# A change to a kernel

A Trainium2 kernel in Tile. Each change is traced through the code before it is run; then its result is given, and at the end why.

## The inputs

From the reference program:

~~~python
D_MODEL = 2048
BATCH = 1
SEQ = 256
DEPTH = 1
PLE_DIM = 256
R_HEADS = 16
R_HEAD = 64
R_WIDTH = R_HEADS * R_HEAD
DECAY_LORA = 64
AAA_LORA = 64
GATE_LORA = 160
R_GN_EPS = 64e-5
RWKV_COLS = 3 * R_WIDTH + DECAY_LORA + AAA_LORA + GATE_LORA
M_HEADS = 8
M_QK = 64
M_V = 128
M_WIDTH = M_HEADS * M_V
CONV_K = 4
CHUNK = 128
M_NORM_EPS = 1e-6
MLSTM_COLS = 2 * M_HEADS * M_QK + 2 * M_WIDTH + 2 * M_HEADS
GATE_COLS = 2 * D_MODEL
IN_COLS = RWKV_COLS + MLSTM_COLS + GATE_COLS
N_GROUPS = 4
EXPERTS_PER_GROUP = 8
N_EXPERTS = N_GROUPS * EXPERTS_PER_GROUP
TOP_K = 2
D_EXPERT = 512
MOE_BLOCK = 128
LN_EPS = 1e-5
ALPHA = (2 * DEPTH) ** 0.25
BETA = (8 * DEPTH) ** -0.25
kernel_name = 'hybrid_rwkv7_mlstm_hmoe_block'
F32 = jnp.float32
~~~

The reference program's inputs, by name, type and shape:

~~~text
x: float32 [1, 256, 2048]
p: float32 [1, 1, 256, 256]
w_in: float32 [1, 2048, 10544]
mu_shift: float32 [1, 3360]
w0: float32 [1, 1024]
w_w2: float32 [1, 64, 1024]
a0: float32 [1, 1024]
w_a2: float32 [1, 64, 1024]
w_g2: float32 [1, 160, 1024]
k_k: float32 [1, 1024]
k_a: float32 [1, 1024]
r_k: float32 [1, 16, 64]
lnx_w: float32 [1, 1024]
lnx_b: float32 [1, 1024]
conv_w: float32 [1, 4, 1024]
conv_b: float32 [1, 1024]
i_bias: float32 [1, 8]
f_bias: float32 [1, 8]
mh_w: float32 [1, 1024]
b_gate: float32 [1, 4096]
w_br: float32 [1, 1024, 2048]
w_bm: float32 [1, 1024, 2048]
w_out: float32 [1, 2048, 2048]
ln1_w: float32 [1, 2048]
ln1_b: float32 [1, 2048]
w_rg: float32 [1, 2048, 4]
b_rg: float32 [1, 4]
w_re: float32 [1, 2048, 32]
b_re: float32 [1, 32]
w_gate: float32 [1, 32, 2048, 512]
w_up: float32 [1, 32, 2048, 512]
w_down: float32 [1, 32, 512, 2048]
w_pg: float32 [1, 2048, 2048]
w_ple: float32 [1, 256, 2048]
ln2_w: float32 [1, 2048]
ln2_b: float32 [1, 2048]
~~~

## The kernel

This version passes the check below. Parts that the changes do not touch are left out, as marked.

~~~python
import math
from collections import deque
from contextlib import ExitStack, nullcontext
import numpy as np
import concourse.bass as bass
import concourse.tile as tile
from concourse import mybir
from concourse._compat import with_exitstack
FT = mybir.dt.float32
FR = mybir.dt.float32r
I32 = mybir.dt.int32
AF = mybir.ActivationFunctionType
# ... lines 13 to 16 left out
T = 256
NE = 32
# ... lines 19 to 28 left out
_CST = {}
_n = 0
for _name, _w in (("ident", 128), ("tris", 128), ("tri", 128), ("blk", 128), ("ones", 128),
                  ("io32", 32), ("eye32", 32), ("eye64", 64), ("nm1", 64), ("lv", 320), ("room", 64),
                  ("row4", 2), ("tile", 1), ("m64", 128)):
    _CST[_name] = _n
    _n += _w
NCST = _n
def _constants():
# ... lines 38 to 40 left out
    def put(name, a):
        c[:, _CST[name]:_CST[name] + a.shape[1]] = a
    put("ident", p == j)
    put("tri", p <= j)
    put("tris", p < j)
# ... lines 46 to 53 left out
    put("eye32", p % 32 == np.arange(32)[None, :])
# ... lines 55 to 57 left out
    return c
def _selectors():
    s = np.zeros((128, 8, 128), np.float32)
    for h in range(8):
        s[h::64, h, :] = 1.0
    return s.reshape(128, 1024)
PG_AT = (3, 4, 5, 7, 8, 11, 12, 14, 15, 16)
RANK = [0, 1, 22, 25, 15, 16, 10, 9, 12, 5, 17, 11, 7, 8, 20, 19, 13, 3, 18, 14, 2, 26, 23, 6, 28, 4, 27, 21, 29, 24,
        30, 31]
N_32, N_64, N_96 = 17, 9, 7
NPG = 206
AHEAD, FAR = 4, 10
SPARE = 12
# ... lines 71 to 77 stand in the diff
Y_BA = 3
Y_END = (2, 2, 2, 1, 1, 1, 1, 1, 1, 1, 3, 1, 1, 1, 1, 1, 1)
Y_PRO = (1, 1, 1, 2, 1, 1, 2, 2, 1, 1, 1, 1, 1, 2, 1, 2)
ORDER = (("m", 0, 0, 1, 2), ("m", 1, 2), ("g", 0), ("m", 1, 0, 1), ("g", 1, 2, 3, 4), ("m", 2, 2, 0, 1), ("g", 5, 6),
         ("m", 3, 2), ("m", 3, 0, 1), ("g", 7, 8, 9, 10, 11, 12, 13, 14, 15))
def _carve(t, off, *dims, p0=0, p1=128):
    n = int(np.prod(dims))
    ap = t[p0:p1, off:off + n]
    if len(dims) > 1:
        names = "abcde"[:len(dims)]
        ap = ap.rearrange("p (%s) -> p %s" % (" ".join(names), " ".join(names)),
                          **{m: d for m, d in zip(names, dims)})
    return ap
@with_exitstack
def hybrid_block(ctx: ExitStack, tc: tile.TileContext, xt, xp, vec, cst, sel8, rows, ln1c, pt, w_lora, w_rkv, w_qk,
# ... lines 93 to 95 left out
    mm = pe.matmul
    sb = ctx.enter_context(tc.tile_pool(name="sb", bufs=1))
# ... lines 98 to 107 left out
    B = [big(i, FR if i in (2, 7, 8, 9, 11) else FT) for i in range(12)]
    M = sb.tile([128, 1024], FT, name="M")
    C = sb.tile([128, NCST - 128], FT, name="C")
# ... lines 111 to 116 left out
    def cst_(name, w=None, o=0):
        return C[:, _CST[name] + o:_CST[name] + o + (w or 128)]
    def v_(name, i):
        return V[:, _VEC[name] + i:_VEC[name] + i + 1]
    ident = cst_("ident")
# ... lines 122 to 136 left out
    lwt = _carve(M, 0, 512)
    lg1t = _carve(M, 512, 128)
    zl = _carve(M, 768, 256)
# ... lines 140 to 156 left out
    def issue(n, q_=sp):
        while state["dma"] < min(n, len(loads)):
            i = state["dma"]
            ncol, src = loads[i]
            dst = wraw[i % 4][:, :src.shape[1] * ncol].rearrange("p (k n) -> p k n", n=ncol)
            q_.dma_start(dst, src)
# ... lines 163 to 168 left out
        slots.append(tuple(_carve(t, o, 512) for t, o in at_))
        fits.append(ok)
        used.append(since)
    def split(n, now):
        while state["split"] < min(n, len(subs)):
# ... lines 174 to 184 left out
            src, (h, l) = wraw[d % 4][:, second * w:second * w + w], (a[:, :w] for a in slots[s_])
            act.activation(h, src, AF.Copy)
            dve.tensor_tensor(l, src, h.bitcast(FT), op=OP.subtract)
# ... lines 188 to 228 left out
    def run(hi):
        i = state["sub"]
        while i < len(subs) and subs[i][0] < hi:
# ... lines 232 to 242 left out
            first, last = k == 0, k + (2 if kind == "T" else 1) == nk
# ... lines 244 to 250 left out
            else:
                x = mv(k)
                mh, ml = x[:, 0], x[:, 1]
                def block(tb, mh=mh, ml=ml, h=h, l=l, first=first, last=last, o=pt_):
                    o, ts_ = o[:, tb, :], slice(tb * 128, tb * 128 + 128)
                    mm(o, mh[:, ts_], h, start=first, stop=False)
# ... lines 257 to 285 left out
    mid = _carve(K1, 3352, 8, 1)
# ... lines 287 to 300 left out
    sets = [{n: _carve(*h[n], *d) for n, d in dims.items()} for h in (homes_a, homes_b)]
# ... lines 302 to 306 left out
    def total(p_, dst=None):
        dst = tmp[0] if dst is None else dst
        n = dst.shape[1]
        act.activation(dst, p_[:, :n, 256:], AF.Copy)
        dve.tensor_tensor(dst, dst, p_[:, :n, :256], op=OP.add)
        return dst
    def total_slow(p_, dst=None):
        dst = tmp[0] if dst is None else dst
        n = dst.shape[1]
        act.activation(dst, p_[:, :n, 256:], AF.Copy)
        yield
        dve.tensor_tensor(dst, dst, p_[:, :n, :256], op=OP.add)
        yield
        return dst
    def shift_mix(dst, src, mu, omu):
        act.activation(dst, src, AF.Identity, bias=0.0, scale=omu)
        dve.scalar_tensor_tensor(dst[:, 1:], src[:, :255], mu, dst[:, 1:], op0=OP.mult, op1=OP.add)
    def shift_chunks(dst, src, mu, omu):
        s = src.rearrange("p (j n) -> p j n", n=64)
        act.activation(dst, s, AF.Identity, bias=0.0, scale=omu)
# ... lines 327 to 330 left out
    def evac_lora(u):
        def f(p_):
            if u == 0:
                t = total(p_)
# ... lines 335 to 338 left out
            total(p_, igfg[:, None, :])
# ... lines 340 to 346 left out
    def evac_mixed(g, w):
        name, lock, old = (("mu_r", "zr", g - 1), ("mu_k", "zr", g - 1), ("mu_v", "zv", g - 2))[w]
        dst = (zr, zk, zv[:, g % 2])[w]
        def f(p_):
            t = yield from total_slow(p_)
# ... lines 352 to 362 left out
    half = (slice(0, 64), slice(64, 128))
# ... lines 364 to 366 left out
    quarter = lambda p_, o=0: p_[:, o:o + 256].rearrange("p (j n) -> p j n", n=64)
    def opening(g):
        zvg = zv[:, g % 2]
        PR, bon, scal, BA, Tm, PT, vN, QK = (sets[g % 2][n] for n in ("PR", "bon", "scal", "BA", "Tm", "PT", "vN", "QK"))
        gg = [sets[g % 2]["gg%d" % c] for c in range(2)]
# ... lines 372 to 390 left out
        mm(pn, cst_("blk"), ss.rearrange("p c t -> p (c t)"), start=True, stop=True)
# ... lines 392 to 397 left out
        for c in range(2):
            act.activation(gg[c], pg[c][:, :256], AF.Copy)
# ... lines 400 to 402 left out
        dve.tensor_copy(mid, cs[:, :, 32:33])
        yield Y_PRO[3]
        act.activation(ss.rearrange("p c t -> p (c t)"), pn, AF.Sqrt)
        dve.tensor_tensor(cs, cs, mid.to_broadcast([128, 8, 65]), op=OP.subtract)
# ... lines 407 to 448 left out
        act.activation(vN.rearrange("p j n -> p (j n)"), pv, AF.Copy)
        for w, a in ((0, Q), (1, Kp)):
# ... lines 451 to 453 left out
            act.activation(QK[:, w].rearrange("p j n -> p (j n)"), pq[:, :384], AF.Copy)
        pb = bank()
        mm(pb, cst_("blk"), zr.rearrange("p c t -> p (c t)"), start=True, stop=True)
# ... lines 457 to 460 left out
        for tb in range(2):
            for i in range(2):
                j = 2 * tb + i
                for w, a in enumerate((Kp, Q)):
                    o = 256 * i + 128 * w
                    for c, q in quads:
                        mm(pBs[tb][q][half[c], o:o + 128].rearrange("p (w t) -> p w t", w=2), a[half[q], j, c, :],
                           PR[half[q], j, :, c, :], start=True, stop=True)
# ... lines 469 to 475 left out
        dve.tensor_tensor(G, BA[:, :, :, 2, :].rearrange("p q j n -> p j q n"),
                          cst_("nm1", 64)[:, None, None, :].to_broadcast([128, 4, 2, 64]), op=OP.mult)
        gf = G.rearrange("p j q n -> p (j q) n")
        dve.tensor_tensor(gf, gf, bc(cst_("eye64", 64), 8), op=OP.add)
# ... lines 480 to 483 left out
    def cross(s):
        for q in range(2):
            pool.tensor_copy(Gx[s][half[q]], Gd[s][half[1 - q], :, q])
    def closing(a, b):
        ends = [ending(g) for g in (a, b)]
        for k in range(11):
            X = bank(), bank()
            up, last = (sets[(k + i) % 2] for i in range(2))
            if k:
                for j in range(4):
                    for c, q in quads:
                        G = Gd[(k + 1) % 2][half[q], j, q, :] if c == q else Gx[(k + 1) % 2][half[q], j, :]
                        mm(X[q][half[c], 256 + 64 * j:320 + 64 * j], G, M1[half[q], c, j, :], start=True, stop=True)
            if k < 10:
                Tm, BA, Xs, vN = (up[n] for n in ("Tm", "BA", "Xs", "vN"))
                for j in range(4):
                    for c, q in quads:
                        mm(X[c][half[q], 64 * j:64 * j + 64], BA[half[c], q, j, 2, :], Tm[half[c], j, q, :], start=True,
                           stop=True)
                if k < 2:
                    px = bank()
                    for q in range(2):
                        for j in range(4):
                            for c in range(2):
                                o = 256 * q + 64 * j
                                mm(px[half[c], o:o + 64], BA[half[c], q, j, 0, :], vN[half[c], j, half[q]], start=True,
                                   stop=True)
                if k in (2, 3):
                    PR, PT, pp = up["PR"], up["PT"], bank()
# ... lines 513 to 515 left out
                    act.activation(PT.rearrange("p j n -> p (j n)"), pp[:, :384], AF.Copy)
                for c in range(2):
                    act.activation(M1[:, c], quarter(X[c]), AF.Copy, scale=-1.0)
                if k < 2:
                    act.activation(Xs.rearrange("p q j n -> p (q j n)"), px, AF.Copy)
            if k:
                Tm, lv = last["Tm"], bc(cst_("lv", 64, (k - 1) // 2 * 64).bitcast(I32), 4)
# ... lines 523 to 541 left out
    def ending(g):
        PR, bon, yN, ysq, Sj, IE, scal, mean, rstd, BA, Tm, UW, Xs, PT, vN, QK = (sets[g % 2][n] for n in (
            "PR", "bon", "yN", "ysq", "Sj", "IE", "scal", "mean", "rstd", "BA", "Tm", "UW", "Xs", "PT", "vN", "QK"))
        wait = iter(Y_END)
        P = (bank(), bank())
        for q in range(2):
            for j in range(4):
                for c in range(2):
                    mm(P[q][half[c], 64 * j:64 * j + 64], Tm[half[c], j, q, :], BA[half[c], q, j, 3, :], start=True,
                       stop=True)
            for j in range(3):
                for c in range(2):
                    o = 256 + 64 * j
                    mm(P[q][half[c], o:o + 64], Tm[half[c], j, q, :], QK[half[c], 0, j, half[q]], start=True,
                       stop=True)
        act.activation(UW[:, 0], P[0][:, :448], AF.Copy, scale=-1.0)
# ... lines 558 to 560 left out
        for j in range(3):
            for w in range(2):
                for c, q in quads:
                    o = 256 + 64 * j
                    lhs, rhs = ((QK[half[c], 1, j, half[q]], vN[half[c], j, half[q]]) if w == 0 else
                                (UW[half[c], q, o:o + 64], Xs[half[c], q, j, :]))
                    mm(P[c][half[q], 64 * j:64 * j + 64], lhs, rhs, start=w == 0, stop=w == 1)
        for j in (1, 2):
            for c, q in quads:
                o = 320 + 64 * j
                mm(P[c][half[q], o:o + 64], PT[half[c], j - 1, half[q]], UW[half[c], q, 256 + 64 * j:320 + 64 * j],
                   start=True, stop=True)
        for j in (1, 2, 3):
            for c, q in quads:
                o = 128 + 64 * j
                mm(P[c][half[q], o:o + 64], PT[half[c], j - 1, half[q]], UW[half[c], q, 64 * j:64 * j + 64],
# ... lines 577 to 580 left out
        for c in range(2):
            dve.tensor_tensor(IE[:, c], P[c][:, 384:].rearrange("p (j n) -> p j n", n=64),
                              bc(cst_("eye64", 64), 2), op=OP.add)
# ... lines 584 to 588 left out
        pick_I = lambda p_, j: [mm(p_[q][half[q], 256 + 64 * c:320 + 64 * c], IE[half[q], c, j - 1, :],
                                   Sj[half[q], c, j - 1, :], start=True, stop=True) for c in range(2) for q in range(2)]
        pick_I((P[0], P[0]), 1)
        for j in range(4):
            for w in range(2):
                for c, q in quads:
                    lhs, rhs = ((BA[half[c], q, j, 1, :], vN[half[c], j, half[q]]) if w == 0 else
                                (UW[half[c], q, 64 * j:64 * j + 64], Xs[half[c], q, j, :]))
                    mm(P[q][half[c ^ q], 64 * j:64 * j + 64], lhs, rhs, start=w == 0, stop=w == 1)
# ... lines 598 to 600 left out
        for q in range(2):
            act.activation(yN[:, :, q], quarter(P[q]), AF.Copy)
# ... lines 603 to 605 left out
        pick_y = lambda j: [mm(P[q][half[c ^ q], 64 * j - 64:64 * j], PR[half[q], j, 1, c, :], Sj[half[q], c, j - 1, :],
# ... lines 607 to 609 left out
        for c, q in quads:
            n = half[q]
# ... lines 612 to 634 left out
        py = bank()
# ... lines 636 to 639 left out
        for c, q in quads:
            act.activation(yT[half[q], c].rearrange("p (j n) -> p j n", j=4), pyc[half[q], c ^ q], AF.Identity,
                           scale=v_("lnx_w", 2 * g + c)[half[q]], bias=v_("lnx_b", 2 * g + c)[half[q]])
# ... lines 643 to 646 left out
        for c in range(2):
            dve.tensor_tensor(yT[:, c], yT[:, c], sets[g % 2]["gg%d" % c], op=OP.mult)
        yield next(wait)
        hi, lo_ = (yr[:, 2 * g:2 * g + 2, n] for n in range(2))
        act.activation(hi, yT, AF.Copy)
# ... lines 652 to 683 left out
    def evac_qk(u):
        w = u // 2
        dst = (qT, kT)[w]
        def f(p_):
            t = yield from total_slow(p_)
            while free["end"] < 3:
                yield
            for c in range(2):
                src, i = t[:, c], 2 * u + c
                d = dst[:, i % 4]
                act.activation(d, src, AF.Identity, scale=v_("cw3", i), bias=v_("conv_b", i))
                for j in range(1, 4):
                    if j == 2:
                        yield
                    dve.scalar_tensor_tensor(d[:, j:], src[:, :256 - j], v_("cw%d" % (3 - j), i), d[:, j:],
# ... lines 699 to 707 left out
    def evac_mv(w):
        def f(p_):
            while free["end"] < 3:
                yield
            for tb in range(2):
                act.activation(vm_[:, tb, 4 * w:4 * w + 4, :128], p_[:, tb].rearrange("p (h n) -> p h n", h=4),
                               AF.Copy)
# ... lines 715 to 720 left out
    def evac_o(u):
        def f(p_):
            while free["end"] < 3:
                yield
            t = yield from total_slow(p_, so[:, 2 * u:2 * u + 2])
# ... lines 726 to 730 left out
    def mlstm():
# ... lines 732 to 753 left out
        mm(pa[:, :8], cst_("tri"), lt1[:, 0], start=True, stop=True)
        mm(pa[:, 8:16], cst_("ones"), lt1[:, 0], start=True, stop=False)
        mm(pa[:, 8:16], cst_("tri"), lt1[:, 1], start=False, stop=True)
# ... lines 757 to 785 left out
        def masked(p):
            ed = ew[p % 2].rearrange("p i (a b) -> p i a b", b=128)[:, :, ::2, :]
            dve.tensor_tensor(ed, ed, cst_("tri")[:, None, None, :].to_broadcast([128, 2, 2, 128]), op=OP.mult)
# ... lines 789 to 812 left out
        def copy_out(p):
            for i, h in heads(p):
                for tb in range(2):
                    act.activation(hN[:, tb, h, :], pair(p, i)[:, tb, :128], AF.Copy, scale=den[:, i, tb:tb + 1])
# ... lines 817 to 862 left out
        for h2 in range(5):
# ... lines 864 to 882 left out
            act.activation(hi, yTm, AF.Copy)
            dve.tensor_tensor(lo_, yTm, hi.bitcast(FT), op=OP.subtract)
            yield 2
    def evac_gate(u):
        def f(p_):
            if u == 8:
                B[11] = big(11)
                gates.append(_carve(B[11], 0, 16, 256))
                homes.extend([(B[11], 2048, 2048), (C, _CST["eye64"], 512), (C, _CST["tri"], 256), (B[11], 512, 512)])
            t = yield from total_slow(p_, gates[u // 8][:, 2 * u % 16:2 * u % 16 + 2])
# ... lines 893 to 898 left out
    def evac_br(u):
        def f(p_):
            gt, t = gates[0][:, 2 * u:2 * u + 2], (yield from total_slow(p_))
            dve.scalar_tensor_tensor(gt, gt, 1.0, t, op0=OP.add, op1=OP.mult)
        return f
    def evac_bm(u):
        def f(p_):
            if u == 0:
                mix.extend(_carve(big(i, FR), 0, 8, 2, 256) for i in (4, 5))
                tmp[0] = M.rearrange("p (a t) -> p a t", t=256)[:, 0::3]
            t = yield from total_slow(p_)
# ... lines 910 to 915 left out
            act.activation(hi, gr, AF.Copy, scale=0.5)
# ... lines 917 to 930 left out
    def add_rows(u, tb, p_):
        x1, = xa
        o = slice(512 * u, 512 * u + 512)
        dve.scalar_tensor_tensor(x1[:, tb, o], x1[:, tb, o], ALPHA, p_[:, tb], op0=OP.mult, op1=OP.add)
    def so_far():
        cmb = _carve(rw, 612, 512)
        act.activation(cmb, held[0], AF.Copy)
        plg.append(bank2())
        for tb in range(2):
            for i, (o, n) in enumerate(((0, 32), (32, 4))):
                mm(plg[0][:, tb, o:o + n], cmb[:, 256 * i + 128 * tb:256 * i + 128 * tb + 128],
                   cst_("eye32", n, 32 - n), start=i == 0, stop=False)
    def close(p_, blocks):
        x1, = xa
        def turn_rows(tb):
# ... lines 946 to 948 left out
            act.activation(xrT()[:, 4:, tb * 128:tb * 128 + 128], pz.rearrange("p (k t) -> p k t", k=4), AF.Copy)
# ... lines 950 to 954 left out
        add_rows(3, 0, p_)
# ... lines 956 to 961 left out
        add_rows(3, 1, p_)
# ... lines 963 to 966 left out
    def evac_out(u):
        def f(p_):
# ... lines 969 to 971 left out
            for tb in range(2):
                add_rows(u, tb, p_)
# ... lines 974 to 977 left out
            for half in range(2):
                pz, k0 = held[1 + (2 * u + half) % 3], 4 * u + 2 * half
# ... lines 980 to 983 left out
                act.activation(fl(xrT()[:, k0 % 8:k0 % 8 + 2]), pz, AF.Copy)
# ... lines 985 to 991 left out
    def place(i):
        if wg_[i] is None:
            wg_[i] = big(i)
        return wg_[i]
    QS = (2, 1, 0, 3)
    seq = []
    for e in (*range(NE - 2), NE - 1):
        seq += [("gu", e, q) for q in QS]
        seq += [("pg", PG_AT.index(e), 0)] if e in PG_AT else []
        seq += [("dn", e, 0), ("dn", e, 1)]
    parts = ("gu", 0, 3)
# ... lines 1003 to 1016 left out
    idle, at = deque((9, 0, 1, 2, 3, 10, 4, 6, 5, 7)), {}
    sp_count = {}
    def load(key, n, x=None, q_=None):
        kind, e, q = key
        w, sp = place(n), q_ or nc.sync
        of = lambda a, i: a[e, i] if x is None else a[bass.ds(x, 1), i].rearrange("o p f -> (o p) f")
        if kind == "pg":
            sp.dma_start(w[:, :18 * NPG], w_pg[e])
        elif kind == "gu":
# ... lines 1026 to 1030 left out
    def fetch(n=99):
        n = min(n, len(idle), len(seq) - len(at))
        while n:
            keys, e = [], seq[len(at)][1]
            kind = seq[len(at)][0]
# ... lines 1036 to 1039 left out
            while n and len(at) < len(seq) and (seq[len(at)][0] == "pg") == (kind == "pg") and seq[len(at)][1] == e:
                key = seq[len(at)]
                at[key] = idle.popleft()
                keys.append(key)
                n -= 1
            with tc.If(sp_count[e][0] > 0) if cond else nullcontext():
                for key in keys:
                    load(key, at[key], sp_count[e][1] if cond else None)
    def refill(keys, last=False):
        if keys:
            was = dict(at), tuple(idle), dict(sp_count)
            release(*keys)
            fetch()
            if not last:
                for d, o in ((at, was[0]), (sp_count, was[2])):
# ... lines 1055 to 1060 left out
    def release(*keys):
        idle.extend(at[key] for key in keys)
# ... lines 1063 to 1095 left out
    at_step[next(i for i, (u, k, _) in enumerate(subs) if u == len(units) - 2 and k == 8)] = lambda: fetch(1)
    second = [u for u, (_, _, _, _, f) in enumerate(units) if f.__qualname__.split(".")[-3] == "evac_gate"][8]
    x_left = next(i for i, (u, k, _) in enumerate(subs) if u == n_in - 1 and k == 8)
# ... lines 1099 to 1101 left out
    ones_0, warm_0 = _carve(M, 768, 128), bank()
# ... lines 1103 to 1105 left out
    for i in range(FILL.get(0, 0)):
# ... lines 1107 to 1118 left out
    def part_x(k0, n=4):
        s, d = slice(k0, k0 + n), xm[k0 // 8][:, k0 % 8:k0 % 8 + n]
        act.activation(d[:, :, 0], xraw[:, s], AF.Copy)
        dve.tensor_tensor(d[:, :, 1], xraw[:, s], d[:, :, 0].bitcast(FT), op=OP.subtract)
    def small():
        act.dma_start(C, cst[:, :NCST - 128])
# ... lines 1125 to 1139 left out
    for s_ in sets:
# ... lines 1141 to 1147 left out
    ptT = _carve(M, 256, 2, 256)
# ... lines 1149 to 1158 left out
    def fold_sums():
        pz = bank()
        mm(pz[:, :36], cst_("ones"), wsum, start=True, stop=True)
        mm(pz[:, 64:100], cst_("ones"), bsum, start=True, stop=True)
        dve.tensor_copy(wsum, pz[:, :36])
        dve.tensor_tensor(brt, brt, pz[:, 64:100], op=OP.add)
        dve.tensor_tensor(bsum[:, :32], cst_("io32", 32), cst_("eye32", 32), op=OP.mult)
        dve.tensor_reduce(ec, bsum[:, :32], axis=AX.X, op=OP.add)
    below = _carve(V, 0, 8, 8)
    def put_below():
        io = cst_("io32", 8)
# ... lines 1170 to 1184 left out
    lgt = _carve(M, 0, 2, 36)
# ... lines 1186 to 1203 left out
    def turn_all():
        for k0 in range(0, 16, 2):
# ... lines 1206 to 1210 left out
            for j in range(2):
                src, w, b = pt_[:, j * 256:j * 256 + 256], lnc[:, 0, k0 + j:k0 + j + 1], lnc[:, 1, k0 + j:k0 + j + 1]
                if j:
                    dve.tensor_scalar(x1T[0][:, k0 + j], src, w, b, op0=OP.mult, op1=OP.add)
                else:
                    act.activation(x1T[0][:, k0 + j], src, AF.Identity, scale=w, bias=b)
        for k0 in range(0, 16, 4):
            for tb in range(2):
# ... lines 1219 to 1221 left out
                src = pt_.rearrange("t (k p) -> t k p", k=4)
                dst = acc[:, tb].rearrange("t (p k) -> t k p", k=16)[:, k0:k0 + 4, :]
                dve.scalar_tensor_tensor(dst, src, ALPHA, dst, op0=OP.mult, op1=OP.add)
    def ple(u):
        n = min(NPG, D - NPG * u)
        o = slice(NPG * u, NPG * u + n)
        w, wp = (_carve(place(at["pg", u, 0]), *a) for a in ((0, 16, NPG), (16 * NPG, 2, NPG)))
# ... lines 1229 to 1243 left out
        sg = _carve(flat(xgo[0]), 0, 2, NPG)[:, :, :n]
# ... lines 1245 to 1248 left out
    def rt(*dims):
        n = int(np.prod(dims))
        a = _carve(M, ro[0], *dims)
        ro[0] += n
        return a
    def better(src, n, count_):
        t = _carve(M, 136 - n, 2, n, n)
        dve.tensor_tensor(t, src[:, :, None, :].to_broadcast([128, 2, n, n]),
                          src[:, :, :, None].to_broadcast([128, 2, n, n]), op=OP.subtract)
# ... lines 1258 to 1262 left out
    lp, le = _carve(M, 72, 2, 4, 8), rt(2, 8)
# ... lines 1264 to 1278 left out
    for i in range(SPARE):
        mm(spare[:, :128], ident, cst_("ones"), start=True, stop=True)
    prk, pct = bank(), bank()
    fe = lambda a, tb: a[:, tb].rearrange("p g e -> p (g e)")
    mm(prk[:, :64], cst_("tris"), msel.rearrange("p s g e -> p (s g e)"), start=True, stop=False)
    mm(prk[:, 32:64], cst_("ones"), fe(msel, 0), start=False, stop=True)
    mm(pct[:, :32], cst_("ones"), fe(msel, 0), start=True, stop=False)
    mm(pct[:, :32], cst_("ones"), fe(msel, 1), start=False, stop=True)
# ... lines 1287 to 1290 left out
    hot0 = _carve(M, 0, 2, 128).rearrange("p s (e n) -> p s e n", e=4)
    def hot_first(e):
        dve.tensor_tensor(hot0[:, :, 2 + e], rnk.rearrange("p s g e -> p s (g e)")[:, :, e:e + 1].to_broadcast([128, 2, 32]),
                          cst_("io32", 32)[:, None, :].to_broadcast([128, 2, 32]), op=OP.is_equal)
# ... lines 1295 to 1325 left out
    turned, one = _carve(rq, 768, 512, p1=32), _carve(st, 160, 32)
# ... lines 1327 to 1329 left out
    def diagonal(dst, a):
        dve.tensor_tensor(kt, a, cst_("eye32", 32), op=OP.mult)
        dve.tensor_reduce(dst, kt, axis=AX.X, op=OP.add)
    def ranks():
        dve.scalar_tensor_tensor(key, counts, 64.0, cst_("io32", 32), op0=OP.mult, op1=OP.subtract)
# ... lines 1335 to 1337 left out
        dve.tensor_scalar(kt[:, :2], cst_("io32", 2), 0.0, 4.0e6, op0=OP.mult, op1=OP.add)
# ... lines 1339 to 1342 left out
        dve.tensor_scalar(key[:, :2], cst_("io32", 2), -1.0, 6.0e4, op0=OP.mult, op1=OP.add)
# ... lines 1344 to 1346 left out
        dve.tensor_scalar(perm, cst_("io32", 32), 1.0e4, rc, op0=OP.add, op1=OP.is_equal)
# ... lines 1348 to 1357 left out
    def sort_rows():
        pz = bank()
        for w, a in enumerate((rnk, wts)):
            for tb in range(2):
                pe.transpose(pz[:32, (2 * w + tb) * 128:(2 * w + tb) * 128 + 128], fe(a, tb), ident)
        act.activation(turned, pz[:32, :], AF.Copy)
    def sort():
        po = bank()
        for i in range(4):
            mm(po[:, 32 * i:32 * i + 32], turned[:, 128 * i:128 * i + 128], perm[:32], start=True, stop=True)
        for a, o in ((rnk, 0), (wts, 64)):
            dve.tensor_copy(a.rearrange("p s g e -> p (s g e)"), po[:, o:o + 64])
    xg = [_carve(B[11], 512 * n, 16, 32) for n in range(2)]
    yo_ = _carve(B[11], 1024, 512)
    SWT = _carve(B[11], 1792, 256)
    yq = _carve(B[11], 2048, 2048)
# ... lines 1374 to 1383 stand in the diff
        return OH[g % 2].rearrange("p s (e n) -> p s e n", e=4)
    def steps(g):
        return [(j, 4 * g - 2 + j) for j in range(4) if g or j > 1]
    def column(a, e):
        return a.rearrange("p s g e -> p s (g e)")[:, :, col(e)]
    def hot_quad(g):
# ... lines 1390 to 1397 stand in the diff
        for k in range(4):
            for j in range(4):
                o = (piece(4 * k + j, w).rearrange("p (a f) -> p a f", a=2) if ("gu", e, q) == parts else
# ... lines 1401 to 1406 stand in the diff
        dve.scalar_tensor_tensor(dst, dst, half, pu[:, 128:256], op0=OP.mult, op1=OP.mult)
    def turn_h(h, ph=None):
        ph = bank() if ph is None else ph
        pe.transpose(ph[:, :128], h, ident)
        act.activation(h, ph[:, :128], AF.Copy)
        return h
    def down(e, hT_, pd=None, cs=range(4), on=False):
        pd = bank() if pd is None else pd
        for c in cs:
            w = _carve(place(at["dn", e, c // 2]), 0, 2, 2048)
            for j in range(4):
                mm(pd[32 * j:32 * j + 32, :], hT_[:, 32 * c:32 * c + 32], w[:, c % 2, 512 * j:512 * j + 512],
                   start=c == 0 and not on, stop=c == 3)
        return pd
    def weigh_group(g):
        for j, e in steps(g):
            dve.tensor_tensor(hots(g)[:, :, j], hots(g)[:, :, j],
# ... lines 1424 to 1427 left out
        act.activation(SWT, pw[:, :256], AF.Copy)
    def scatter(p0=0, p1=128, fresh=False):
        for j in range(4):
            o = slice(512 * j, 512 * j + 512)
            for tb in range(2):
                pz = bank()
                mm(pz, SWT[p0:p1, tb * 128:tb * 128 + 128], yq[p0:p1, o], start=True, stop=True)
                if fresh:
                    dve.tensor_copy(acc[:, tb, o], pz)
                else:
                    dve.tensor_tensor(acc[:, tb, o], acc[:, tb, o], pz, op=OP.add)
    def hot(dst, e, base, n):
        dve.tensor_scalar(rsh, column(rnk, e), float(-base), None, op0=OP.add)
        for tb in range(2):
# ... lines 1442 to 1448 stand in the diff
        for tb in range(2):
# ... lines 1450 to 1455 stand in the diff
    def turned_to(dst, pz, i=slice(0, 4)):
        n = i.stop - i.start
        w, b = (lnc[:, m].rearrange("p (j i) -> p i j", i=4)[:, i, :, None].to_broadcast([128, n, 4, 32])
                for m in range(2))
        d = dst.rearrange("p (j i) s -> p i j s", i=4)[:, i]
        dve.tensor_tensor(d, pz.rearrange("p (i j s) -> p i j s", i=4, s=32)[:, i], w, op=OP.mult)
        dve.tensor_tensor(d, d, b, op=OP.add)
    def turn(yo, dst):
        pz = bank()
        for i in range(4):
            pe.transpose(pz[:, 128 * i:128 * i + 128], yo[:, 128 * i:128 * i + 128], ident)
        turned_to(dst, pz)
    def first_rows(dst):
        oh, rk = hots(0)[:, :, 2], ranks()
        o = lambda i, j=0: slice(512 * j + 128 * i, 512 * j + 128 * i + 128)
        def picked(i):
            pz = bank()
            for tb in range(2):
                for j in range(4):
                    mm(pz[32 * j:32 * j + 32, o(i)], oh[:, tb, :], x1[:, tb, o(i, j)], start=tb == 0, stop=tb == 1)
            act.activation(yo_[:, o(i)], pz[:, o(i)], AF.Copy)
        def laid(i):
            pt_ = bank()
            pe.transpose(pt_[:, o(i)], yo_[:, o(i)], ident)
            turned_to(dst, pt_, slice(i, i + 1))
        next(rk)
        picked(QS[0])
        picked(QS[1])
        laid(QS[0])
        for n in range(4):
            if n < 2:
                picked(QS[n + 2])
            if n < 3:
                laid(QS[n + 1])
# ... lines 1490 to 1494 left out
    def gather_over(e, base, dst):
        hot(OHo, e, base, 1)
        turn(pick(OHo), dst)
    def filling(e, pu):
        for i in range(FILL.get(e, 0)):
            mm(pu[:32, 384:385], cst_("ones", 32)[:32], cst_("ones", 1)[:32], start=True, stop=True)
    def hot_over(e, base, r, at=512):
        oh = _carve(r, at, 2, 128)
        hot(oh, e, base, 4)
        return oh.bitcast(FT)
    def turn_over(e, oh, ws, pw=None):
        pw = bank() if pw is None else pw
        for tb in range(2):
            pe.transpose(pw[:, tb * 128:tb * 128 + 128], oh[:, tb], ident)
        for tb in range(2):
            mm(pw[:, 256:257], oh[:, tb], column(wts, e)[:, tb:tb + 1], start=tb == 0, stop=tb == 1)
        dve.tensor_copy(ws, pw[:, 256:257])
        return pw
    def put_over(pw, r):
        act.activation(_carve(r, 1024, 256), pw[:, :256], AF.Copy)
    def weights_over(e, base, r):
        put_over(turn_over(e, hot_over(e, base, r), wsl), r)
    def split_over(pd, ws, yh, yl):
        act.activation(yh, pd, AF.Copy, scale=ws)
        dve.scalar_tensor_tensor(yl, pd, ws, yh.bitcast(FT), op0=OP.mult, op1=OP.subtract)
    def scatter_over(pd, r, zs, ws=wsl, *more):
        sets = [(_carve(r, 1024, 256), _carve(r, 0, 512), _carve(r, 512, 512)), *more]
        if pd is not None:
            split_over(pd, ws, *sets[0][1:])
        steps_ = [(o, y) for o, *ys in sets for y in ys]
        for tb in range(2):
            pz = [bank() if z is None else z for z in zs[4 * tb:4 * tb + 4]]
            for i, (oht, y) in enumerate(steps_):
                for j, z in enumerate(pz):
                    q = slice(32 * j, 32 * j + 32)
                    mm(z, oht[q, tb * 128:tb * 128 + 128], y[q], start=i == 0, stop=i == len(steps_) - 1)
            for j, z in enumerate(pz):
                o = slice(512 * j, 512 * j + 512)
                dve.tensor_tensor(acc[:, tb, o], acc[:, tb, o], z, op=OP.add)
    def rest(e, c, base, n, x):
        if base < T:
            with tc.If(c > base):
                gather_over(e, base, xgo[0])
                pu = bank()
                for q in QS:
                    at["gu", e, q] = n
                    load(("gu", e, q), n, x)
                    up_part(e, q, xgo[0], pu[:, :256])
                glu(pu, hbo[0])
                r, pd = passing(FR), bank2()[:, 0]
                turn_h(hbo[0])
                for q in range(2):
                    at["dn", e, q] = n
                    load(("dn", e, q), n, x)
                    down(e, hbo[0], pd, range(2 * q, 2 * q + 2))
# ... lines 1550 to 1558 left out
    lr = flat(xgo[0])
    lj = _carve(yq, 512, 2, 512)
    same = flat(xgo[1])[:, :128]
    statz = _carve(flat(xgo[1]), 128, 2, 4, 6)
    oh_l = OH[0]
    ar = _carve(M, 256, 512)
    wrow, idx = V1[:, 3:4], V1[:, 4:5].bitcast(I32)
    mvj, dj, sj, mrow, rrow, stj = V1[:, 5:7], V1[:, 7:8], V1[:, 8:9], V1[:, 9:10], V1[:, 10:11], V1[:, 11:17]
    def last_ready():
# ... lines 1568 to 1570 left out
        dve.tensor_copy(same.rearrange("p (j n) -> p j n", j=4),
                        cst_("eye32", 32)[:, None, :].to_broadcast([128, 4, 32]))
    def spread_rows(ln2):
        r = passing(FR)
        rh, rl, sel = _carve(r, 0, 512), _carve(r, 512, 512), _carve(r, 1024, 2, 128)
        act.activation(rh, lr, AF.Copy)
        dve.tensor_tensor(rl, lr, rh.bitcast(FT), op=OP.subtract)
        dve.tensor_copy(sel, cst_("eye32", 2)[:, :, None].to_broadcast([128, 2, 128]))
        for j in range(4):
            n = slice(32 * j, 32 * j + 2)
            for i in range(2):
# ... lines 1582 to 1584 left out
                act.activation(ln2[:, i, 512 * j:512 * j + 512], pz, AF.Copy)
    s1z, s2z, piv, dz = (_carve(M, o, n) for o, n in ((256, 4), (260, 4), (264, 1), (265, 1)))
    def last_scatter(junk):
        for j in range(4):
            o = slice(512 * j, 512 * j + 512)
            for tb in (1, 0):
# ... lines 1591 to 1595 left out
                else:
                    act.activation(junk[:, o], z, AF.Copy, accum_out=s1z[:, j:j + 1])
                    if j == 0:
                        act.activation(piv, s1z[:, :1], AF.Copy, scale=-1.0 / 512)
# ... lines 1600 to 1608 left out
    def norm_all(ln2, ob, summed=False):
# ... lines 1610 to 1622 left out
        for tb in range(2):
            for u in range(4):
# ... lines 1625 to 1627 left out
                if 4 * tb + u in LN2_POOL:
                    act.activation(z, z, AF.Copy, scale=mv[:, tb, 1:2])
# ... lines 1630 to 1635 left out
    def rows_ready():
# ... lines 1637 to 1639 left out
        for tb in range(2):
            mm(pw[:, 1:2], oh_l[:, tb, :], cst_("row4", 1, tb), start=tb == 0, stop=tb == 1)
        dve.tensor_scalar(wrow, pw[:, :1], 0.5, None, op0=OP.mult)
        dve.tensor_tensor(idx, pw[:, 1:2], cst_("tile", 1), op=OP.add)
    def rows_out(pd):
        z = _carve(passing(), 0, 512)
        dve.bn_stats(stj, pd)
        dve.bn_aggr(mvj, stj)
        pz = bank()
        mm(pz[:, :1], same, mvj[:, :1], start=True, stop=True)
        dve.scalar_tensor_tensor(dj, pz[:, :1], -0.25, mvj[:, :1], op0=OP.mult, op1=OP.add)
        dve.scalar_tensor_tensor(sj, dj, dj, mvj[:, 1:2], op0=OP.mult, op1=OP.add)
        mm(pz[:, 1:2], same, sj, start=True, stop=True)
        dve.tensor_scalar(mrow, pz[:, :1], 0.25, None, op0=OP.mult)
        act.activation(rrow, pz[:, 1:2], AF.Sqrt, scale=0.25, bias=eps_l)
        dve.scalar_tensor_tensor(z, pd, mrow, lj[:, 0], op0=OP.subtract, op1=OP.mult)
        dve.reciprocal(rrow, rrow)
        dve.scalar_tensor_tensor(z, z, rrow, lj[:, 1], op0=OP.mult, op1=OP.add)
        pool.indirect_dma_start(out=out.rearrange("t (j n) -> (t j) n", j=4),
                                out_offset=bass.IndirectOffsetOnAxis(ap=idx, axis=0), in_=z, in_offset=None,
# ... lines 1660 to 1666 stand in the diff
        with tc.If(c > 0, label="rare"):
            x = which(e, ENG.Pool)
            keys = [("gu", e, q) for q in QS] + [("dn", e, q) for q in range(2)]
            at.update({key: places[t % 2] for t, key in enumerate(keys)})
            hot(oh, e, 0, 4)
            turn(pick(oh[:, :, :32]), xgo[0])
            pu = bank()
            for q in QS:
                load(("gu", e, q), at["gu", e, q], x, pool)
                up_part(e, q, xgo[0], pu[:, :256])
            glu(pu, hbo[0])
            turn_h(hbo[0])
            dve.tensor_tensor(oh, oh, column(wts, e)[:, :, None].to_broadcast([128, 2, 128]), op=OP.mult)
            pw, pd = bank(), bank2()[:, 0]
            for tb in range(2):
                pe.transpose(pw[:, tb * 128:tb * 128 + 128], oh[:, tb, :], ident)
            act.activation(SWT, pw[:, :256], AF.Copy)
            for q in range(2):
                load(("dn", e, q), at["dn", e, q], x, pool)
                down(e, hbo[0], pd, range(2 * q, 2 * q + 2))
            act.activation(ar, pd, AF.Copy)
            for tb in range(2):
                for j in range(4):
                    q, o, pz = slice(32 * j, 32 * j + 32), slice(512 * j, 512 * j + 512), bank()
                    mm(pz, SWT[q, tb * 128:tb * 128 + 128], ar[q], start=True, stop=True)
                    dve.tensor_tensor(acc[:, tb, o], acc[:, tb, o], pz, op=OP.add)
            for key in keys:
                del at[key]
    rows_0 = first_rows(xg[0])
    ln2 = None
    CE = (ENG.PE, ENG.Activation, ENG.DVE)
    for e in range(NE - 2):
        g, i = (e + 2) // 4, (e + 2) % 4
# ... lines 1700 to 1725 stand in the diff
                pick(OHo, None, flat(xgo[0]))
                own(QS[0])
                turn(flat(xgo[0]), xgo[0])
# ... lines 1729 to 1739 stand in the diff
                        sets(pu1)
                        refill(back)
                else:
# ... lines 1743 to 1763 stand in the diff
                    largest()
# ... lines 1765 to 1772 stand in the diff
            if e == 0:
                turn_h(hb)
# ... lines 1775 to 1782 stand in the diff
        if e == 2:
            x_at = idle.popleft()
            x1T.append(_carve(place(x_at), 0, 16, 256))
# ... lines 1786 to 1791 stand in the diff
            cn = count(nxt, engines=CE + (ENG.SP,))
            tc.mark_branch_hint_location(f"up{nxt}", cn > 32, engines=(ENG.PE,))
        if e == NE - 6:
            cr = count(NE - 2, engines=CE + (ENG.Pool,))
            tc.mark_branch_hint_location("rare", cr > 0, engines=(ENG.PE,))
        turn(yo_, xg[(e + 1) % 2])
        if over_next:
            next_over(nxt)
        if i == 0:
            scatter(64 if g == 1 else 0, fresh=g == 1)
        if e == 3:
            turn_all()
        if e in PG_AT:
            ple(PG_AT.index(e))
        if e == NE - 6:
            hot(oh_l, NE - 1, 0, 4)
# ... lines 1808 to 1810 left out
        if e == NE - 4:
            ln2, ob = (_carve(place(n), 0, 2, 2048) for n in late)
            rows_ready()
            spread_rows(ln2)
        if nxt == NE - 1:
            weigh_group(g)
        if e:
            pd = down(e, hb)
        for j in range(4):
            act.activation(yq[32 * i:32 * i + 32, 512 * j:512 * j + 512], pd[32 * j:32 * j + 32, :], AF.Copy)
        if i == 3 and nxt < NE - 1:
            weigh_group(g)
        done = [("dn", e, 0), ("dn", e, 1)]
        if over:
            with tc.If(c > 32) as few:
                zs = [pu[:, 0], pu[:, 1]] + [None] * 6
                if more:
                    y2, oht2 = flat(xgo[0]), yo_[:, :256]
                    oh2 = _carve(flat(xgo[1]), 0, 2, 128)
                    hot(oh2, e, 64, 4)
                    pd = down(e, hbo[0])
                    split_over(pd, wso, _carve(r, 0, 512), _carve(r, 512, 512))
                    with tc.If(c < 65) as one_set:
                        refill(done)
# ... lines 1835 to 1841 stand in the diff
                        scatter_over(None, r, zs, wso, (oht2, y2))
                else:
                    pd = down(e, hbo[0])
                    refill(done)
                    scatter_over(pd, r, zs, wso)
            with few.Else():
                refill(done, True)
        elif e:
            release(*done)
            fetch()
        if over_next:
            c = cn
# ... lines 1854 to 1859 left out
    up_part(e, QS[0], xg[0], pul)
    next(na)
    for q in QS[1:]:
        up_part(e, q, xg[0], pul)
    for _ in range(LAST_N):
        next(na)
    pick(oh_l[:, :, :32], acc, False, pd)
    glu(pul, hb, wrow)
    act.activation(sm[:, 15:16], one_c, AF.Sqrt)
    warm = bank()
    for i in range(2 * SPARE_L):
        if i == SPARE_L:
            turn_h(hb)
        mm(warm[:, :128], ident, cst_("ones"), start=True, stop=True)
# ... lines 1874 to 1877 left out
    act.activation(dz, _carve(place(at["dn", e, 1]), 0, 1), AF.Copy)
    for tb in range(2):
        act.dma_start(out[tb * 128:tb * 128 + 128, :], ob[:, tb])
    down(e, hb, pd, on=True)
    rows_out(pd)
    with tc.If(load_most() > 96, label="far"):
# ... lines 1884 to 1889 left out
        pick(oh_l[:, :, :32], acc, False, pd)
        rows_out(down(NE - 1, hb, pd, on=True))
def _layout(i):
# ... lines 1893 to 1896 left out
    tiles = lambda w, c: A(np.stack([kp(w[:, o:o + c], w.shape[0] // 128) for o in range(0, w.shape[1], c)]))
# ... lines 1898 to 1942 left out
    gu = np.stack([f(n).reshape(NE, 128, 4, 4, 512).transpose(0, 1, 3, 2, 4) for n in ("w_gate", "w_up")], 4)
    gu = gu.transpose(0, 2, 1, 3, 4, 5).reshape(NE, 4, 128, 4096)
    gu[0, 3] = gu[0, 3].reshape(128, 4, 2, 4, 128).transpose(0, 1, 3, 2, 4).reshape(128, 4096)
    a["w_gate"], a["w_up"] = A(gu[:, :2]), A(gu[:, 2:])
# ... lines 1947 to 1956 left out
def kernel(**inputs):
# ... lines 1958 to 1969 left out
    for i, (shape, dtype) in enumerate(_OUTS):
# ... lines 1971 to 1977 left out
~~~

## The check

Each version is built for the chip and then run in the instruction-level simulator with its race detector on. The run must end, and the outputs must be finite and agree with the reference within bounds. A version can fail by a data race, a semaphore race, a deadlock, NaN or inf, wrong values, a read of memory that it has not written, or a refusal by the build. The simulator fills memory that was never written with NaN and refuses most reads of bytes that still belong to an earlier tile. Tile gives a tile its slot at its first write; tiles of one tag take their slots in the order in which the code first writes them, while other ready work may be reordered; a deadlock over slots is found when the kernel is built.

## Change 1, to the kernel above

~~~diff
--- before.py
+++ after.py
@@ -71,7 +71,7 @@
 SPARE_0 = 12
 LN2_POOL = (0, 2, 4, 6)
 LAST_N = 5
-FILL = {0: 8, 4: 22, 8: 45, 9: 36, 11: 36, 12: 55, 16: 37, 17: 36, 19: 8, 23: 29}
+FILL = {0: 32, 4: 38, 5: 36, 7: 40, 8: 57, 9: 36, 11: 48, 12: 82, 13: 20, 16: 57, 17: 36, 19: 3, 23: 57}
 SPARE_L = 5
 HOOK_W = (-4, 2, 8, 14, 20, 26)
 Y_LV = (2, 2, 1, 1, 1, 1, 1, 1, 1, 1)
@@ -1374,10 +1374,11 @@
     OH = [_carve(M, 0, 2, 128), _carve(B[11], 1536, 2, 128)]
     hb = _carve(M, 768, 128)
     OHo = _carve(M, 896, 2, 32)
-    OHn = _carve(M, 960, 2, 32)
+    pairs = _carve(M, 960, 2, 32)
     rsh = sm[:, 12:14]
     wsl, wsl2, wso = sm[:, 14:15], V1[:, 17:18], V1[:, 18:19]
     xgo = [_carve(C, _CST[n], 16, 32) for n in ("eye64", "tris")]
+    OHn = _carve(C, _CST["tris"], 2, 32)
     hbo = [_carve(sm, 32, 128), _carve(V, 0, 128)]
     flat = lambda a: a.rearrange("p k s -> p (k s)")
     def hots(g):
@@ -1390,8 +1391,8 @@
         for j, e in steps(g):
             dve.tensor_tensor(hots(g)[:, :, j], column(rnk, e)[:, :, None].to_broadcast([128, 2, 32]),
                               cst_("io32", 32)[:, None, :].to_broadcast([128, 2, 32]), op=OP.is_equal)
-    def first(e, pz=None):
-        return pick(hots((e + 2) // 4)[:, :, (e + 2) % 4], pz=pz)
+    def first(e, pz=None, mid=None):
+        return pick(hots((e + 2) // 4)[:, :, (e + 2) % 4], pz=pz, mid=mid)
     def up_part(e, q, xs, pu):
         n = at.get(("gu", e, q))
         w = n if n is None else place(n)
@@ -1401,6 +1402,23 @@
                      _carve(w, 0, 4, 2, 512)[:, k, :, 128 * j:128 * j + 128])
                 mm(pu[32 * j:32 * j + 32].rearrange("p (a f) -> p a f", a=2), xs[:, 4 * k + q, :], o,
                    start=q == QS[0] and k == 0, stop=q == QS[-1] and k == 3)
+    def up_wide(e, q, xs, pu):
+        w = _carve(place(at["gu", e, q]), 0, 4, 2, 512)
+        for k in range(4):
+            for h in range(2):
+                n = 32 * (2 * h + k % 2)
+                mm(pu[n:n + 32].rearrange("p (a f) -> p a f", a=2), xs[:, 4 * k + q, :],
+                   w[:, k, :, 256 * h:256 * h + 256], start=q == QS[0] and k < 2, stop=q == QS[-1] and k > 1)
+    def parted(pu, part):
+        act.activation(part[:, :256], pu[:, :256], AF.Copy)
+        dve.tensor_copy(part[:, 256:], pu[:, 256:])
+    def folded(pu, part, dst):
+        for a in range(2):
+            for c in range(2):
+                o, f = 128 * a, 256 * a + 128 * c
+                mm(pu[:, o:o + 128].rearrange("p (h c t) -> p c h t", h=2, c=2)[:, c], part[:, f:f + 128],
+                   pairs, start=True, stop=True)
+        glu(pu, dst)
     def glu(pu, dst, half=0.5):
         act.activation(dst, pu[:, :128], AF.Tanh, scale=0.5)
         dve.scalar_tensor_tensor(dst, dst, 1.0, pu[:, :128], op0=OP.add, op1=OP.mult)
@@ -1442,7 +1460,7 @@
             dve.tensor_scalar(dst[:, tb, :].rearrange("p (j n) -> p j n", j=n),
                               cst_("io32", 32)[:, None, :].to_broadcast([128, n, 32]), rsh[:, tb:tb + 1], None,
                               op0=OP.is_equal)
-    def pick(oh, src=None, yo=None, pz=None):
+    def pick(oh, src=None, yo=None, pz=None, mid=None):
         src = x1 if src is None else src
         yo = yo_ if yo is None else yo
         pz = bank() if pz is None else pz
@@ -1450,6 +1468,8 @@
             for j in range(4):
                 mm(pz[32 * j:32 * j + 32, :], oh[:, tb, :], src[:, tb, 512 * j:512 * j + 512], start=tb == 0,
                    stop=tb == 1 and yo is not False)
+        if mid:
+            mid()
         if yo is not False:
             act.activation(yo, pz, AF.Copy)
         return yo
@@ -1660,7 +1680,6 @@
                                 bounds_check=4 * T - 1, oob_is_err=False)
     def next_over(e):
         hot(OHo, e, 32, 1)
-        hot(OHn, e, 64, 1)
     def rare(places, c):
         e = NE - 2
         oh = _carve(flat(xgo[1]), 176, 2, 128)
@@ -1700,26 +1719,31 @@
         over, more = e > 1 and RANK[e] < N_32, e > 1 and RANK[e] < N_64
         nxt = e + 1 if e < NE - 3 else NE - 1
         pu = bank2()
-        pu0, pu1 = (pu[:, n, :256] for n in range(2))
+        pu0, pu1 = (pu[:, n] for n in range(2))
+        up = up_wide if e else lambda e, q, xs, p_: up_part(e, q, xs, p_[:, :256])
+        def own_done(pz=None):
+            parted(pu0, yo_)
+            first(nxt, pz, lambda: folded(pu0, yo_, hb))
         if over:
             pu2 = bank2()
-            pz, ph = pu2[:, 1], pu[:, 0, 256:384]
+            pz = pu2[:, 1]
             r = passing(FR)
             back = [("gu", e, q) for q in QS]
             if i == 3 and nxt < NE - 1:
                 hot_quad(g + 1)
-            own = lambda q: up_part(e, q, xg[e % 2], pu0)
+            own = lambda q: up(e, q, xg[e % 2], pu0)
             def sets(*pus):
                 for q in QS:
                     if q in QS[1 + len(pus):]:
                         own(q)
                     if q == QS[-1]:
-                        glu(pu0, hb)
-                        first(nxt, pz)
+                        own_done(pz)
                     for n, p_ in enumerate(pus):
-                        up_part(e, q, xgo[n], p_)
+                        up(e, q, xgo[n], p_)
+                        if q == QS[-1]:
+                            parted(p_, flat(xgo[n]))
                 for n, p_ in enumerate(pus):
-                    glu(p_, hbo[n])
+                    folded(p_, flat(xgo[n]), hbo[n])
             with tc.If(c > 32, label=f"up{e}") as few:
                 if more:
                     tc.mark_branch_hint_location(f"more{e}", c > 64, engines=(ENG.PE,))
@@ -1729,11 +1753,12 @@
                 own(QS[1])
                 oh = hot_over(e, 32, r)
                 if more:
+                    hot(OHn, e, 64, 1)
                     with tc.If(c > 64, label=f"more{e}") as two_sets:
                         pick(OHn, None, flat(xgo[1]))
                         own(QS[2])
                         turn(flat(xgo[1]), xgo[1])
-                        sets(pu1, pu2[:, 0, :256])
+                        sets(pu1, pu2[:, 0])
                         refill(back)
                         filling(e, pu2[:, 0])
                     with two_sets.Else():
@@ -1743,21 +1768,17 @@
                     sets(pu1)
                     refill(back)
                     filling(e, pu2[:, 0])
-                turn_h(hb, ph)
                 put_over(turn_over(e, oh, wso), r)
-                turn_h(hbo[0])
             with few.Else():
                 for q in QS:
                     own(q)
-                glu(pu0, hb)
-                first(nxt, pz)
-                turn_h(hb, ph)
+                own_done(pz)
                 refill(back, True)
         else:
             for q in QS:
                 if e == 0:
                     next(rows_0)
-                up_part(e, q, xg[e % 2], pu0)
+                up(e, q, xg[e % 2], pu0)
                 if e == 0 and q == QS[1]:
                     put_order()
                     expert_weights()
@@ -1765,8 +1786,8 @@
                 if e == 0 and q == QS[2]:
                     next(rows_0, None)
                     sort_rows()
-            glu(pu0, hb)
             if e == 0:
+                glu(pu0, hb)
                 sort()
             if i == 3 and nxt < NE - 1:
                 hot_quad(g + 1)
@@ -1775,8 +1796,7 @@
                 pd = down(e, hb)
                 first(nxt)
             else:
-                first(nxt)
-                turn_h(hb)
+                own_done()
             release(*(("gu", e, q) for q in (QS if e else QS[:3])))
         if e == NE - 5:
             late = idle.popleft(), idle.popleft()
@@ -1786,6 +1806,9 @@
             acc = _carve(place(idle.popleft()), 0, 2, 2048)
         if e == 0:
             release(("dn", e, 0), ("dn", e, 1))
+            pool.memset(pairs, 0.0)
+            for n in range(0, 128, 32):
+                pool.tensor_copy(pairs[n:n + 32, n // 64], cst_("eye32", 32)[n:n + 32])
         fetch()
         over_next = 1 < nxt < NE - 1 and RANK[nxt] < N_32
         if over_next:
@@ -1835,7 +1858,7 @@
                         scatter_over(None, r, zs, wso)
                     with one_set.Else():
                         turn_over(e, oh2, wsl2, pu2[:, 1])
-                        down(e, turn_h(hbo[1]), pu2[:, 0])
+                        down(e, hbo[1], pu2[:, 0])
                         refill(done)
                         act.activation(oht2, pu2[:, 1, :256], AF.Copy)
                         act.activation(y2, pu2[:, 0], AF.Copy, scale=wsl2)
~~~

### Trace

1. The hunks in order.
   - `FILL` gets new counts and keys.
   - `pairs` takes M[960:1024], and `OHn` moves to C at `_CST["tris"]`.
   - `first` and `pick` gain `mid`.
   - `up_wide`, `parted` and `folded` are new.
   - `next_over` no longer writes `OHn`; the "more" branch does.
   - `pu0` and `pu1` become whole banks, and the third set takes `pu2[:, 0]` whole.
   - `own_done` replaces glu, first and turn_h, and the `turn_h` calls for `hbo[0]` and `hbo[1]` go.
   - `pairs` is built by Pool at e == 0.

2. Does `up_wide` cover and accumulate correctly? For k=0, h=0, n=0; for k=1, h=0, n=32; for h=1, n=64 and 96. k=2 returns to n=0 and 64, k=3 to 32 and 96. `start=q == QS[0] and k < 2` fires once per quadrant, on its first matmul (q=2). `stop=q == QS[-1] and k > 1` fires on the last (q=3, k=2 or 3). Per the Trainium skill's PSUM page, the start clears bits per bank × quadrant, so the four groups in one bank stay independent. The output is 32 × 2 × 256 = 512 fp32, exactly one bank. The moving slice is `[128, 2, 256]`, the same shape per partition. Quadrant 2h+c holds the partial sum over k of parity c for features 256h to 256h+255, with gate in columns 0-255 and up in 256-511. All 128 partitions × 512 columns are written, so `parted` reads nothing unwritten.

3. Does `folded` give the layout that `down` expects? `pairs[n:n + 32, n // 64]` gives rows 0-31 and 32-63 an identity in block 0, and rows 64-95 and 96-127 one in block 1; `pool.memset(pairs, 0.0)` zeroes the rest. For a=0, c=1: lhsT is part[:, 128:256], output [m, h, t] = part[64h+t, 128+m] + part[64h+32+t, 128+m], which joins the two parities for feature 256h+128+m. Its column is 64h+32+t, so chunk 2h+c sits at 32·(2h+c). `down` reads `hT_[:, 32 * c:32 * c + 32]` with weight chunk c of 128 features. This matches the old transposed layout. For a=1, o=128 and f=256 or 384 select the up half, and `glu` reads `pu[:, :128]` and `pu[:, 128:256]`. Every removed `turn_h` is therefore covered: `hb`, `hbo[0]` and `hbo[1]` come out already turned.

4. Can the fold's four `start=True` matmuls destroy one another? They write disjoint columns: c=0 takes 0-31 and 64-95, c=1 takes 32-63 and 96-127, offset by 128a. None accumulates afterward, and a start clears bits, not data. They overwrite `pu0` only after `parted` has read it; Tile orders that write after the two reads.

5. `parted` has ACT read columns 0-255 and DVE read 256-511 of the same bank. Is that a collision? The PSUM page says that even read against read on one bank × quadrant collides. Both accesses are through one PSUM tensor, for which Tile's bank tracker serializes same-bank pairs of two engines, so they are ordered.

6. Is `yo_` free when `parted(pu0, yo_)` writes it? Its last content went through `turn(yo_, xg[(e + 1) % 2])` at the end of the previous step. For e=1 that is after e=0's `first(nxt)`. Inside `pick`, `mid()` reads `yo_` in the fold before `act.activation(yo, pz, AF.Copy)` overwrites it, an ordinary ordered WAR. The one-hots used by `first` are in OH at M[0:256] or B[11][1536:1792], outside `yo_` at 1024-1535. `oht2 = yo_[:, :256]` is written only after the next turn.

7. `parted(p_, flat(xgo[n]))` overwrites the operand of the matmuls just issued. Is any of it read again? It happens only for q == QS[-1], after all k of that set, and no later q exists. The fold then reads it outside the q loop. Afterward `y2` and `oh2` reuse xgo[0] and xgo[1] behind those reads.

8. `OHn` is C[128:192], inside xgo[1] = C[128:640]. In the taken branch, `pick(OHn, None, flat(xgo[1]))` reads `OHn` in matmuls into a bank and then copies over it; the copy depends on those matmuls through both the bank and the WAR. In the untaken branch `OHn` itself overwrites only C[128:192]. The printed reader of `tris`, `mm(prk[:, :64], cst_("tris"), ...)`, comes before the expert loop. `same` and `statz` also live in xgo[1]: experts with RANK < 9 and e > 1 are 9, 12, 13, 17, 20, 23, 25. The call of `last_ready` is in left-out lines, but its data shares xgo[1] with conditional writes at 25 already. With the write gone from `next_over`, no expert outside that list touches the region through `OHn`.

9. Who writes `pairs` before its first read? Pool at e == 0, from `cst_("eye32", 32)` at C[672:704], between xgo[1]'s end 640 and xgo[0]'s start 704, so it is intact. The first reader is e=1's fold. Memset and copies are fp32 SBUF operations, legal on Pool; each Q7 core rereads only its own partitions, and Tile adds the wait. Neighbors in M are `hb` 768-895 and `OHo` 896-959; `ar` ends at 768 and `ptT` at 768. `tmp[0]` over M[768:1024] belongs to the earlier phase. Old `OHn` was first written at e=3 for expert 4, so a left-out temporary at 960 during e=1 or 2 cannot be excluded from print, but none is printed.

10. e=0 keeps `up_part` with `p_[:, :256]`, because `("gu", 0, 3)` has its special layout; its `glu` then `turn_h(hb)` remain. The last expert, `rest` and `rare` also keep `up_part`, `glu` and `turn_h` on matching layouts. Weights for e ≥ 1 use the plain `4, 2, 512` view, and `up_wide` reads `at` before `refill` or `release`.

11. `filling` writes `pu2[:32, 384:385]`. After two sets, column 384 was already copied by `parted`, and the fold's result is in 0-255; start leaves data alone. With one set nothing reads that column. Keys 5, 7 and 13 have RANK 16, 9 and 8, so they are over experts. The overwritten `ones` bytes are finite and the result is unused.

12. Slots: the fold needs no new bank, and the ones used by `turn_h(hb)` and `turn_h(hbo[0])` disappear. `pz = pu2[:, 1]` does not collide with the third set in `pu2[:, 0]`. In `scatter_over`, `pu[:, 0]` and `pu[:, 1]` are rewritten after the glus read them. SBUF does not grow.

13. The riskiest new access is `parted` overwriting xgo and `yo_` between matmuls; the `q == QS[-1]` condition and the position of `mid()` before the copy close it. The layout algebra in step 3 agrees with `down`. The remaining doubt is M[960:1024] in left-out lines. The forecast is a pass.

Verdict before the run: it passes the check (chance of passing: 86 in 100).

### Result

The version passed the check. It also gave the right result on a Trainium2 chip.

## Why change 1 passed

A near version failed with a data race:

~~~text
PsumBankConflict: PSUM bank conflict (core 0): PE WRITE(dps_7870) and the earlier PE WRITE(dps_7870) both use PSUM bank 6, partitions 0-31, and nothing orders them: the earlier instruction is PE instruction #5275 and engine PE is only synchronized with PE instructions through #5266. PSUM collision: two Tensor Engine matmuls from different row tiles (stationary operands at SBUF partitions 0 and 64, tiling mode 64x128) write the same PSUM bank quadrant (partitions 0-127 and 0-127) without ordering. The PE array runs different row tiles of one tiling mode concurrently; on trn2 this is NRT error 1004 (PSUM_COLLISION) at 4 or more fp32 columns per matmul and silently wrong sums at 1-2 columns.
[cut]
~~~

From that version to this one:

~~~diff
--- before.py
+++ after.py
@@ -72,5 +72,5 @@
 LN2_POOL = (0, 2, 4, 6)
 LAST_N = 5
-FILL = {0: 8, 4: 22, 8: 45, 9: 36, 11: 36, 12: 55, 16: 37, 17: 36, 19: 8, 23: 29}
+FILL = {0: 32, 4: 38, 5: 36, 7: 40, 8: 57, 9: 36, 11: 48, 12: 82, 13: 20, 16: 57, 17: 36, 19: 3, 23: 57}
 SPARE_L = 5
 HOOK_W = (-4, 2, 8, 14, 20, 26)
@@ -1375,8 +1375,9 @@
     hb = _carve(M, 768, 128)
     OHo = _carve(M, 896, 2, 32)
-    OHn = _carve(M, 960, 2, 32)
+    pairs = _carve(M, 960, 2, 32)
     rsh = sm[:, 12:14]
     wsl, wsl2, wso = sm[:, 14:15], V1[:, 17:18], V1[:, 18:19]
     xgo = [_carve(C, _CST[n], 16, 32) for n in ("eye64", "tris")]
+    OHn = _carve(C, _CST["tris"], 2, 32)
     hbo = [_carve(sm, 32, 128), _carve(V, 0, 128)]
     flat = lambda a: a.rearrange("p k s -> p (k s)")
@@ -1415,7 +1416,7 @@
         for a in range(2):
             for c in range(2):
-                for h, n in enumerate(half):
-                    o, f = 128 * a + 32 * (2 * h + c), 256 * a + 128 * c
-                    mm(pu[:, o:o + 32], part[n, f:f + 128], cst_("eye32", 32)[n], start=True, stop=True)
+                o, f = 128 * a, 256 * a + 128 * c
+                mm(pu[:, o:o + 128].rearrange("p (h c t) -> p c h t", h=2, c=2)[:, c], part[:, f:f + 128],
+                   pairs, start=True, stop=True)
         glu(pu, dst)
     def glu(pu, dst, half=0.5):
@@ -1680,5 +1681,4 @@
     def next_over(e):
         hot(OHo, e, 32, 1)
-        hot(OHn, e, 64, 1)
     def rare(places, c):
         e = NE - 2
@@ -1754,4 +1754,5 @@
                 oh = hot_over(e, 32, r)
                 if more:
+                    hot(OHn, e, 64, 1)
                     with tc.If(c > 64, label=f"more{e}") as two_sets:
                         pick(OHn, None, flat(xgo[1]))
@@ -1806,4 +1807,7 @@
         if e == 0:
             release(("dn", e, 0), ("dn", e, 1))
+            pool.memset(pairs, 0.0)
+            for n in range(0, 128, 32):
+                pool.tensor_copy(pairs[n:n + 32, n // 64], cst_("eye32", 32)[n:n + 32])
         fetch()
         over_next = 1 < nxt < NE - 1 and RANK[nxt] < N_32
~~~

The easiest place to break is the fold of the two k-parities in `folded`. The terms to be added sit in different partitions of `part`, 64h and 64h+32, and both h halves must land in one PSUM bank. Here each matmul takes `part[:, f:f + 128]`, all 128 partitions, against `pairs`, whose zero rows keep the halves apart. With the whole contraction in use, no two fold matmuls occupy different row tiles. `pool.memset(pairs, 0.0)` and the four copies of `eye32` make the selector before expert 1 needs it.

The near version looped over `half` with `part[n, f:f + 128]` and `cst_("eye32", 32)[n]`. Its stationary operands therefore began at partitions 0 and 64 and held 64 rows, as in the message: "stationary operands at SBUF partitions 0 and 64, tiling mode 64x128". Both wrote partitions 0-127 of one bank, at different columns, and nothing ordered them. The message gives no source line, but these are the only 64-row matmuls that the repair takes out, and with them gone the check passes.

The deciding rule is in the message and in the Trainium skill's PSUM page: different row tiles may not write one bank × quadrant at the same time, and disjoint columns do not help. At 32 columns per matmul the message's error 1004 applies; no chip run of the near version is shown.

The trace in hindsight. The forecast was right. Step 3 decided it: its sum over both parities through `pairs` gives the turned layout. It did not name the row-tile hazard that this full contraction avoids, and step 4's disjoint columns alone would not have closed it.

Step 9 is false in "each Q7 core rereads only its own partitions". The cores count from the operand's start, so the copy at partition 32 has core 0 write partitions 32-47, which core 2 cleared in the memset that starts at 0. What orders them is the wait that Tile adds, which the step also names.

Step 6 is incomplete in "Its last content went through `turn(yo_, xg[(e + 1) % 2])`". After an expert with a third set, columns 0-255 of `yo_` last held `oht2`, which is written after that turn and read by `scatter_over`. The next `parted` must wait for those reads too, an ordinary WAR that Tile orders.

Steps 8 and 9 rested partly on left-out lines. The result settles the doubt about M[960:1024] for this run.

To carry over. When a matmul is rewritten to combine partition groups in one PSUM bank, check the start partition and height of every stationary operand: slices in different row tiles of one tiling mode must not write one bank × quadrant without an order, even in disjoint columns. One full-height matmul with a zero-padded selector avoids the hazard.
